# A change to a kernel

A Trainium2 kernel in Tile. Each change is traced through the code before it is run; then its result is given, and at the end why.

## The inputs

From the reference program:

~~~python
D_MODEL = 1024
BATCH = 1
SEQ = 256
DEPTH = 1
HEAD_DIM = 64
SB_HEADS = 6
NSA_HEADS = 6
NSA_KV_GROUPS = 2
NSA_GROUP = NSA_HEADS // NSA_KV_GROUPS
MEM_HEADS = 4
MEM_TOKENS = 256
N_BRANCHES = 3
SB_W = SB_HEADS * HEAD_DIM
NSA_W = NSA_HEADS * HEAD_DIM
NSA_KV_W = NSA_KV_GROUPS * HEAD_DIM
MEM_W = MEM_HEADS * HEAD_DIM
IN_WIDTHS = (SB_W, SB_W, SB_W, NSA_W, 6 * NSA_KV_W, NSA_HEADS * 3, MEM_W, N_BRANCHES * D_MODEL)
IN_DIM = sum(IN_WIDTHS)
SB_Q_BLOCK = 128
NSA_Q_BLOCK = 64
CMP_LEN = 32
CMP_STRIDE = 16
SEL_BLOCK = 64
N_SELECT = 16
WINDOW = 512
FORCED_SCORE = 1e4
PEER_HEADS = 8
PEER_N_KEYS = 128
PEER_N_EXPERTS = PEER_N_KEYS * PEER_N_KEYS
PEER_QUERY_DIM = 256
PEER_TOPK = 16
PEER_T_BLOCK = 32
RMS_EPS = 1e-6
NEG_INF = -1e30
kernel_name = 'hybrid_sb_nsa_mem_peer_block'
_drawn_inputs = setup_inputs
def setup_inputs(seed: int = 0) -> dict:
    key = jax.random.key(seed)
    ks = jax.random.split(key, 24)
    f32 = jnp.float32
    L, D = DEPTH, D_MODEL
    half = PEER_QUERY_DIM // 2
    def nrm(k, shape, scale):
        return jax.random.normal(k, shape, f32) * scale
    return {
        'x': nrm(ks[0], (BATCH, SEQ, D), 1.0),
        'mem': nrm(ks[1], (BATCH, MEM_TOKENS, D), 1.0),
        'mix_norm_g': 1.0 + nrm(ks[2], (L, D), 0.02),
        'mem_norm_g': 1.0 + nrm(ks[3], (L, D), 0.02),
        'w_in': nrm(ks[4], (L, D, IN_DIM), D ** -0.5),
        'b_merge': nrm(ks[5], (L, N_BRANCHES * D), 0.02),
        'cmp_pe_k': nrm(ks[6], (L, CMP_LEN, HEAD_DIM), 0.02),
        'cmp_pe_v': nrm(ks[7], (L, CMP_LEN, HEAD_DIM), 0.02),
        'cmp_w_k': nrm(ks[8], (L, CMP_LEN, HEAD_DIM, HEAD_DIM), (CMP_LEN * HEAD_DIM) ** -0.5),
        'cmp_w_v': nrm(ks[9], (L, CMP_LEN, HEAD_DIM, HEAD_DIM), (CMP_LEN * HEAD_DIM) ** -0.5),
        'w_mem_kv': nrm(ks[10], (L, D, 2 * MEM_W), D ** -0.5),
        'w_sb_br': nrm(ks[11], (L, SB_W, D), SB_W ** -0.5),
        'w_nsa_br': nrm(ks[12], (L, NSA_W, D), NSA_W ** -0.5),
        'w_mem_br': nrm(ks[13], (L, MEM_W, D), MEM_W ** -0.5),
        'w_out': nrm(ks[14], (L, D, D), D ** -0.5),
        'ffn_norm_g': 1.0 + nrm(ks[15], (L, D), 0.02),
        'peer_w_q': nrm(ks[16], (L, D, PEER_HEADS * PEER_QUERY_DIM), D ** -0.5),
        'peer_subkeys': nrm(ks[17], (L, PEER_HEADS, 2, PEER_N_KEYS, half), half ** -0.5),
        'peer_u': nrm(ks[18], (L, PEER_N_EXPERTS, D), D ** -0.5),
        'peer_v': nrm(ks[19], (L, PEER_N_EXPERTS, D), 0.3),
        'final_norm_g': 1.0 + nrm(ks[20], (D,), 0.02),
    }
def setup_inputs(seed=0):
    import zlib
    import numpy as np
    out = dict(_drawn_inputs(seed))
    spreads = {}
    factors = {'mix_norm_g': 3.171,
     'mem_norm_g': 8.0,
     'b_merge': 6.228,
     'cmp_pe_k': 64.0,
     'cmp_pe_v': 38.474,
     'ffn_norm_g': 18.704,
     'final_norm_g': 8.7}
    for name, (base, spread) in spreads.items():
        noise = np.random.default_rng([zlib.crc32(name.encode()), seed]).standard_normal(out[name].shape)
        drawn = base * np.exp(spread * noise) if base else spread * noise
        out[name] = __import__('jax').numpy.asarray(drawn.astype(out[name].dtype))
    for name, factor in factors.items():
        out[name] = (out[name] * factor).astype(out[name].dtype)
    return out
~~~

## The kernel

This version passes the check below. Parts that the changes do not touch are left out, as marked.

~~~python
from contextlib import ExitStack
import numpy as np
import concourse.bass as bass
import concourse.tile as tile
from concourse import mybir
from concourse._compat import with_exitstack
from concourse.masks import make_identity
F32 = mybir.dt.float32
F32R = mybir.dt.float32r
BF = mybir.dt.bfloat16
F16 = mybir.dt.float16
I32 = mybir.dt.int32
U32 = mybir.dt.uint32
AF = mybir.ActivationFunctionType
OP = mybir.AluOpType
AX = mybir.AxisListType
PSUM = bass.MemoryType.PSUM
T = 256
D = 1024
NEG = -1e30
EPS = 1e-6
SLOPES = [float(np.float32(2.0 ** (-8.0 * (h + 1) / 6))) for h in range(6)]
GSCALE = 32768.0
N_W = 82
GH = 64
N_WARM = 12
RAW_BUFS = 3
S_BUFS = 3
@with_exitstack
def hybrid_block(ctx, tc, xt, memt, wst, cmpw, subk, cols, cpe, fng, ut, vt, out):
    nc = tc.nc
    const = ctx.enter_context(tc.tile_pool(name="const", bufs=1))
    big = ctx.enter_context(tc.tile_pool(name="big", bufs=1))
    hb = ExitStack()
    hbp = hb.enter_context(tc.tile_pool(name="hbp", bufs=1, side="right"))
    rawp = ctx.enter_context(tc.tile_pool(name="rawp", bufs=RAW_BUFS))
    sp1 = ctx.enter_context(tc.tile_pool(name="sp1", bufs=S_BUFS))
    sp2 = ctx.enter_context(tc.tile_pool(name="sp2", bufs=S_BUFS))
    psj = ctx.enter_context(tc.tile_pool(name="psj", bufs=2, space=PSUM))
    ctx.enter_context(tc.manual_schedule())
    raws = {}
    nc.scalar.preload_act_table_set("natural_log_exp_and_others")
    def load_raw(r):
        kind, i = raw_list[r]
        t = rawp.tile([128, 2, 1024], F32, name="raw")
        src = {"w": wst, "u": ut, "v": vt}[kind]
        nc.sync.dma_start(t, src[2 * i:2 * i + 2].rearrange("n p c -> p n c"))
        raws[r] = t
    raw_list = [("w", i) for i in range(N_W // 2)]
    job_raw = {}
    for r, (kind, i) in enumerate(raw_list):
        job_raw[kind, i] = r
    u_order = uv_order()
    for kind, i in u_order:
        if i % 2 == 0:
            job_raw[kind, i // 2] = len(raw_list)
            raw_list.append((kind, i // 2))
    pa = ExitStack()
    pA = pa.enter_context(tc.tile_pool(name="pA", bufs=1))
    wk = pa.enter_context(tc.tile_pool(name="wk", bufs=2))
    psa = pa.enter_context(tc.tile_pool(name="psa", bufs=1, space=PSUM))
    xT = pA.tile([128, 8, T], F32, name="xT")
    cc = const.tile([128, 48], F32, name="cc")
    nc.scalar.dma_start(cc, cols)
    next_raw = [0]
    def prefetch(n):
        while next_raw[0] < min(n, len(raw_list)):
            load_raw(next_raw[0])
            next_raw[0] += 1
    nc.sync.dma_start(xT[:, 0:2], xt[:, 0:2])
    raw0 = rawp.tile([128, 2, 1024], F32, name="raw")
    raws[0] = raw0
    nc.sync.dma_start(raw0[:, 0], wst[0])
    nc.sync.dma_start(xT[:, 2:5], xt[:, 2:5])
    nc.sync.dma_start(xT[:, 5:8], xt[:, 5:8])
    nc.sync.dma_start(raw0[:, 1], wst[1])
    next_raw[0] = 1
    prefetch(2)
    mT = big.tile([128, 8, T], F32, name="x2")
    warm = const.tile([128, 512], BF, name="warm")
    nc.vector.memset(warm, 0.0)
    pw = psa.tile([128, 512], F32, name="av")
    for _ in range(N_WARM):
        nc.tensor.matmul(pw, warm[:, 0:128], warm, start=True, stop=True)
    g_mix, g_mem, g_ffn, b_mrg = cc[:, 0:8], cc[:, 8:16], cc[:, 16:24], cc[:, 24:48]
    ident = const.tile([128, 128], F32, name="ident")
    make_identity(nc, ident)
    ones = const.tile([128, 128], F32, name="ones")
    nc.gpsimd.memset(ones, 1.0)
    nhalf = const.tile([128, 2], F32, name="nhalf")
    nc.gpsimd.memset(nhalf, -0.5)
    sqx = pA.tile([128, 8, T], F32, name="nat")
    for k in range(8):
        nc.gpsimd.tensor_tensor(sqx[:, k], xT[:, k], xT[:, k], op=OP.mult)
    nones = pA.tile([128, 128], F32, name="nones")
    nlow = pA.tile([128, 128], F32, name="nlow")
    identb = pA.tile([128, 128], BF, name="identb")
    zb = pA.tile([128, 128], F32, name="zb")
    mskf = pA.tile([128, 128], F32, name="mskf")
    mskb = pA.tile([128, 128], BF, name="mskb")
    dist = pA.tile([128, T], F32, name="dist")
    abias = pA.tile([128, 6, T], F32, name="abias")
    distc = pA.tile([128, 2, 16], F32, name="distc")
    cbias = pA.tile([128, 2, 3, 2, 16], F32, name="cbias")
    rowok = pA.tile([128, 2], F32, name="rowok")
    def late_consts():
        nc.gpsimd.memset(nones, -1.0)
        nc.gpsimd.affine_select(nlow, nones, pattern=[[-1, 128]], compare_op=OP.is_ge, fill=0.0,
                                base=0, channel_multiplier=1)
        nc.vector.tensor_copy(identb, ident)
        nc.gpsimd.memset(zb, 0.0)
        nc.gpsimd.affine_select(mskf, zb, pattern=[[1, 128]], compare_op=OP.is_gt, fill=NEG,
                                base=0, channel_multiplier=-1)
        nc.vector.tensor_copy(mskb, mskf)
        nc.gpsimd.iota(dist, pattern=[[-1, T]], base=128, channel_multiplier=1,
                       allow_small_or_imprecise_dtypes=True)
        nc.gpsimd.iota(distc, pattern=[[128, 2], [-16, 16]], base=-31, channel_multiplier=1,
                       allow_small_or_imprecise_dtypes=True)
        for h in range(6):
            nc.vector.tensor_scalar(abias[:, h], dist, -SLOPES[h], None, op0=OP.mult)
            nc.gpsimd.affine_select(abias[:, h], abias[:, h], pattern=[[-1, T]], compare_op=OP.is_ge,
                                    fill=NEG, base=128, channel_multiplier=1)
        for qt in range(2):
            for a in range(3):
                for g in range(2):
                    nc.vector.tensor_scalar(cbias[:, qt, a, g], distc[:, qt], -SLOPES[a + 3 * g], None,
                                            op0=OP.mult)
            c = cbias[:, qt].rearrange("p a g n -> p (a g) n")
            nc.gpsimd.affine_select(c, c, pattern=[[0, 6], [-16, 16]], compare_op=OP.is_ge, fill=NEG,
                                    base=128 * qt - 31, channel_multiplier=1)
        nc.gpsimd.memset(cbias[:, :, :, :, 15:16], NEG)
        nc.gpsimd.memset(rowok, 1.0)
        nc.gpsimd.affine_select(rowok[:, 0:1], rowok[:, 0:1], pattern=[[0, 1]], compare_op=OP.is_ge,
                                fill=0.0, base=-31, channel_multiplier=1)
    s1, s2 = {}, {}
    n_split = [0]
    def split(key, parts=1):
        kind, i = key
        r = raws[job_raw[kind, i // 2]]
        a = sp1.tile([128, 1024], F32R, name="s1")
        b = sp2.tile([128, 1024], F32R, name="s2")
        src = r[:, i % 2]
        eng = nc.gpsimd if on_pool(key) else nc.vector
        w = 1024 // parts
        for n in range(parts):
            c = slice(n * w, n * w + w)
            nc.scalar.activation(a[:, c], src[:, c], AF.Copy)
            eng.tensor_tensor(b[:, c], src[:, c], a[:, c].bitcast(F32), op=OP.subtract)
        s1[key], s2[key] = a, b
    def hsplit(dst1, dst2, src, g):
        nc.scalar.activation(dst1, src, AF.Copy, scale=g)
        nc.vector.scalar_tensor_tensor(dst2, src, g, dst1.bitcast(F32), op0=OP.mult, op1=OP.subtract)
    def ssq(ps, d, sq):
        for t in range(2):
            nc.tensor.matmul(ps[:, t:t + 1], sq[:, t * 128:t * 128 + 128], ones[:, 0:1],
                             start=(d == 0 and t == 0), stop=True, skip_group_check=True)
    def rms_a(ps, name):
        rs = const.tile([128, 2], F32, name=name + "r")
        nc.vector.tensor_scalar(rs, ps, 1.0 / D, EPS, op0=OP.mult, op1=OP.add)
        nc.gpsimd.tensor_tensor(rs, rs, nhalf, op=OP.pow)
        dg = wk.tile([128, 2, 128], F32, name="diag", tag="w1", bufs=4)
        for t in range(2):
            nc.vector.tensor_scalar(dg[:, t], ident, rs[:, t:t + 1], None, op0=OP.mult)
        return rs, dg
    def rms_b(rs, dg, name):
        rb = wk.tile([128, T], F32, name="rmb", tag="w1", bufs=4) if name == "rm" else \
            big.tile([128, T], F32, name=name + "b")
        p = psa.tile([128, T], F32, name="pt", bufs=2)
        nc.tensor.matmul(p, ones, dg.rearrange("p a b -> p (a b)"), start=True, stop=True)
        nc.vector.tensor_copy(rb, p)
        return rs, rb
    def mm3(dst, l1, l2, r1, r2, first, last):
        nc.tensor.matmul(dst, l1, r1, start=first, stop=False)
        nc.tensor.matmul(dst, l1, r2, start=False, stop=False)
        nc.tensor.matmul(dst, l2, r1, start=False, stop=last)
    order = [("w", i) for i in range(N_W)] + list(u_order)
    pos = {k: n for n, k in enumerate(order)}
    done_split = [0]
    LOOK = 2
    waiting = []
    def defer(k, fn, pre=False):
        waiting.append([k, fn, pre])
    def run_deferred(all_=False, pre=False):
        for w in [w for w in waiting if all_ or w[2] == pre]:
            w[0] -= 1
            if w[0] <= 0 or all_:
                waiting.remove(w)
                w[1]()
    def ahead(key):
        run_deferred(pre=True)
        ahead_split(key)
        run_deferred()
    def ahead_split(key):
        n = pos[key] + LOOK
        while done_split[0] <= min(n, len(order) - 1):
            k = order[done_split[0]]
            r = job_raw[k[0], k[1] // 2]
            prefetch(r + 1)
            split(k)
            done_split[0] += 1
            nxt = done_split[0]
            if nxt < len(order):
                prefetch(job_raw[order[nxt][0], order[nxt][1] // 2] + 1)
        prefetch(min(len(raw_list), job_raw[order[min(n, len(order) - 1)][0], order[min(n, len(order) - 1)][1] // 2] + RAW_BUFS - 1))
    hA1 = big.tile([128, 8, T], F32R, name="hA1")
    hA2 = big.tile([128, 8, T], F32R, name="hA2")
    for k in range(2):
        hsplit(hA1[:, k], hA2[:, k], xT[:, k], g_mix[:, k:k + 1])
    split(order[0], 2)
    done_split[0] = 1
    for k in range(2, 8):
        hsplit(hA1[:, k], hA2[:, k], xT[:, k], g_mix[:, k:k + 1])
    def t_job(i, h1, h2, evac, zb=False):
        key = ("w", i)
        ahead(key)
        a = s1[key].rearrange("p (k c) -> p k c", k=8)
        b = s2[key].rearrange("p (k c) -> p k c", k=8)
        p = psa.tile([128, T], F32, name="z", bufs=3) if zb else psj.tile([128, T], F32, name="pj")
        for k in range(8):
            mm3(p, a[:, k], b[:, k], h1[:, k], h2[:, k], k == 0, k == 7)
        if evac is not None:
            evac(p)
        return p
    def n_jobs(i0, n, kper, width, h1, h2, evac):
        ps = [psj.tile([128, width], F32, name="pj") for _ in range(2)]
        for n_ in range(n):
            key = ("w", i0 + n_)
            ahead(key)
            ks = list(range(n_ * kper, min(8, (n_ + 1) * kper)))
            a = s1[key][:, :kper * width].rearrange("p (k c) -> p k c", k=kper)
            b = s2[key][:, :kper * width].rearrange("p (k c) -> p k c", k=kper)
            for t in range(2):
                for k in ks:
                    kk = k - n_ * kper
                    ts = slice(t * 128, (t + 1) * 128)
                    mm3(ps[t], h1[:, k, ts], h2[:, k, ts], a[:, kk], b[:, kk], k == 0, k == 7)
                if n_ == n - 1:
                    evac(ps[t], t)
            tick()
    steps, ran, now = [], {}, [0]
    def step(name, fn, deps, cost=1):
        steps.append((name, fn, deps, cost))
    def did(name):
        ran[name] = now[0]
    def tick(limit=1):
        now[0] += 1
        n = 0
        for st in list(steps):
            name, fn, deps, cost = st
            if n + cost > limit:
                continue
            if all(d in ran and now[0] - ran[d] >= k for d, k in deps):
                fn()
                ran[name] = now[0]
                steps.remove(st)
                n += cost
    rmsx, rmsm = [], []
    def get_rms():
        return rmsx
    def ev_q(dst):
        def f(p):
            rs, rb = get_rms()
            nc.vector.scalar_tensor_tensor(dst, p, 0.125, rb, op0=OP.mult, op1=OP.mult)
        return f
    def ev_k(dst, which=None):
        def f(p):
            rs, rb = which() if which else get_rms()
            nc.vector.tensor_tensor(dst, p, rb, op=OP.mult)
        return f
    sbq = [pA.tile([128, T], F32, name=f"sbq{i}") for i in range(3)]
    sbk = [pA.tile([128, T], F32, name=f"sbk{i}") for i in range(3)]
    sbv = pA.tile([128, 2, 384], F32, name="sbv")
    nq = [pA.tile([128, T], F32, name=f"nq{i}") for i in range(3)]
    nk = [pA.tile([128, T], F32, name=f"nk{i}") for i in range(2)]
    ck = pA.tile([128, T], F32, name="ck")
    cv = pA.tile([128, T], F32, name="cv")
    nv = pA.tile([128, 2, 256], F32, name="nv")
    gate = pA.tile([128, 2, 3, 3, 2], F32, name="gate")
    mq = [pA.tile([128, T], F32, name=f"mq{i}") for i in range(2)]
    mk = [pA.tile([128, T], F32, name=f"mk{i}") for i in range(2)]
    mv = pA.tile([128, 2, 256], F32, name="mv")
    at1 = pA.tile([128, 8, T], F32R, name="at1")
    at2 = pA.tile([128, 8, T], F32R, name="at2")
    zt, at = {}, {}
    def sb_scores(h):
        pr, hs = h // 2, slice((h % 2) * 64, (h % 2) * 64 + 64)
        z = psa.tile([128, 384], F32, name=("z", "pt")[h % 2], bufs=(3, 2)[h % 2])
        zt[h] = z
        q, k = sbq[pr][hs], sbk[pr][hs]
        nc.tensor.matmul(z[:, 0:256], k[:, 0:128], q, start=True, stop=True)
        nc.tensor.matmul(z[:, 256:384], k[:, 128:256], q[:, 128:256], start=False, stop=True,
                         skip_group_check=True)
        e = wk.tile([128, 384], F32, name="e", tag="w2", bufs=5)
        zt[h, "sp"] = e
        def f1_():
            nc.scalar.activation(e, z, AF.Abs)
            nc.scalar.activation(e, e, AF.Exp, scale=-1.0)
            nc.scalar.activation(e, e, AF.Ln, bias=1.0)
        def f2_():
            nc.vector.scalar_tensor_tensor(e, z, 0.0, e, op0=OP.max, op1=OP.add)
            for c in (0, 256):
                nc.gpsimd.affine_select(e[:, c:c + 128], e[:, c:c + 128], pattern=[[1, 128]],
                                        compare_op=OP.is_gt, fill=0.0, base=0, channel_multiplier=-1)
        defer(1, f1_)
        defer(2, f2_)
    def sb_sums(h):
        z, sp = zt[h], zt[h, "sp"]
        kw = dict(start=False, skip_group_check=True)
        nc.tensor.matmul(z[:, 0:256], nlow, sp[:, 0:256], stop=True, **kw)
        nc.tensor.matmul(z[:, 128:256], nones, sp[:, 256:384], stop=True, **kw)
        nc.tensor.matmul(z[:, 256:384], nlow, sp[:, 256:384], stop=True, **kw)
        nc.tensor.matmul(z[:, 0:128], identb, mskb, stop=True, **kw)
        nc.tensor.matmul(z[:, 256:384], identb, mskb, stop=True, **kw)
        if h % 2 == 0:
            at[h // 2] = wk.tile([128, 2, 384], F32, name="sba", tag="w4", bufs=3)
        a = at[h // 2]
        defer(1, lambda: nc.scalar.activation(a[:, h % 2], z, AF.Exp))
    def out_split(i, p):
        def f():
            for s in range(2):
                r = slice(s * 64, s * 64 + 64)
                nc.scalar.activation(at1[r, i], p[r, s], AF.Copy)
                nc.vector.tensor_tensor(at2[r, i], p[r, s], at1[r, i].bitcast(F32), op=OP.subtract)
        defer(1, f)
    def sb_out(pr):
        p = psa.tile([128, 2, T], F32, name="av")
        cs = slice(pr * 128, pr * 128 + 128)
        a = at[pr]
        nc.tensor.matmul(p, sbv[:, 0, cs], a[:, :, 0:256], start=True, stop=True)
        nc.tensor.matmul(p[:, :, 128:256], sbv[:, 1, cs], a[:, :, 256:384], start=False, stop=True,
                         skip_group_check=True)
        out_split(pr, p)
    cs_ = {}
    def cmp_shift(which):
        src = ck if which == 0 else cv
        if which == 0:
            cs_["kb"] = pA.tile([128, 2, 2, T], F32, name="nat")
# ... lines 338 to 347 left out
    def cmp_shift2(which):
        kb = cs_["kb", which]
        pe = cpet[:, which]
        for rows, g in ((slice(64, 128), 0), (slice(0, 64), 1)):
            v = kb[rows, g, 0:240].rearrange("p (n l) -> p n l", l=16)
            nc.vector.tensor_tensor(v, v, pe[rows, None, :].to_broadcast([64, 15, 16]), op=OP.add)
    def cmp_mm(which):
        kb = cs_["kb", which]
        w = cw[which].rearrange("p (b c) -> p b c", c=128)
        p = psa.tile([128, 2, 15], F32, name="pt", bufs=2)
        for l in range(16):
            nc.tensor.matmul(p, w[:, l], kb[:, :, l:240:16], start=(l == 0), stop=(l == 15))
        if which == 0:
            load_cw(1)
            t = pA.tile([128, 2, 16], F32, name="kct")
# ... lines 363 to 367 left out
        else:
            t = wk.tile([128, 3, 2, 16], F32, name="vct", bufs=1)
# ... lines 370 to 374 left out
    def cmp_vt():
        t = cs_["vct"]
        pv = psa.tile([96, 128], F32, name="pt", bufs=2)
        nc.tensor.transpose(pv, t.rearrange("p a g n -> p (a g n)"), ident)
        vb = pA.tile([96, 3, 128], F32, name="vb")
        nc.gpsimd.memset(vb, 0.0)
        for a in range(3):
            nc.vector.tensor_copy(vb[a * 32:a * 32 + 32, a], pv[a * 32:a * 32 + 32])
        cs_["vb"] = vb
    def cmp_scores():
        p = psa.tile([128, 2, 3, 32], F32, name="pt", bufs=2)
# ... lines 386 to 389 left out
        s = wk.tile([128, 12, 16], F32, name="cs", bufs=1)
        nc.vector.tensor_tensor(s, p.rearrange("p q a (g n) -> p (q a g) n", g=2),
                                cbias.rearrange("p q a g n -> p (q a g) n"), op=OP.add)
        m = wk.tile([128, 3, 12], F32, name="cm", bufs=1)
# ... lines 394 to 397 left out
        def f2_():
            nc.vector.tensor_reduce(m[:, 1], s, axis=AX.X, op=OP.add)
            nc.vector.reciprocal(m[:, 2], m[:, 1])
            for qt in range(2):
                nc.vector.scalar_tensor_tensor(
                    m[:, 2, qt * 6:qt * 6 + 6], gate[:, qt, 0].rearrange("p a g -> p (a g)"),
                    rowok[:, qt:qt + 1], m[:, 2, qt * 6:qt * 6 + 6], op0=OP.mult, op1=OP.mult)
            nc.vector.tensor_tensor(s, s, m[:, 2, :, None].to_broadcast([128, 12, 16]), op=OP.mult)
        defer(2, f2_)
    def cmp_t():
        s = cs_["pc"].rearrange("p (q b) n -> p q (b n)", q=2)
        p = psa.tile([96, 2, 128], F32, name="pt", bufs=2)
        for qt in range(2):
            nc.tensor.transpose(p[:, qt], s[:, qt], ident)
        t = pA.tile([96, T], F32, name="pct")
        defer(1, lambda: nc.scalar.activation(t, p.rearrange("p a b -> p (a b)"), AF.Copy))
        cs_["pct"] = t
    P = {}
    def nsa_s(a, qt):
        n = 128 * (qt + 1)
        pt = wk.tile([128, 2, 2, n], F32, name=f"np{qt}", tag=("w2", "w4")[qt], bufs=(5, 3)[qt])
        P[a, qt] = pt
        st = wk.tile([128, 3, 2, 2], F32, name="nst", bufs=3)
        zs = [psa.tile([128, 2, n], F32, name="z", bufs=3) for _ in range(2)]
# ... lines 422 to 432 left out
        def f():
            for g in range(2):
                for br in range(2):
                    nc.scalar.activation(pt[:, g, br], pt[:, g, br], AF.Exp, bias=st[:, 0, g, br:br + 1],
                                         accum_out=st[:, 1, g, br:br + 1])
        defer(1, f)
        defer(2, lambda: nsa_n(a, qt), True)
    def nsa_n(a, qt):
        st, pt = P[a, qt, "st"], P[a, qt]
        nc.vector.reciprocal(st[:, 2], st[:, 1])
        nc.vector.tensor_tensor(st[:, 2], st[:, 2], gate[:, qt, 1:3, a].rearrange("p b g -> p g b"),
                                op=OP.mult)
        for g in range(2):
            for br in range(2):
                nc.vector.tensor_scalar(pt[:, g, br], pt[:, g, br], st[:, 2, g, br:br + 1], None, op0=OP.mult)
    def nsa_t(a, br):
        p0 = psa.tile([128, 2, 256], F32, name="pt", bufs=2)
# ... lines 450 to 452 left out
        t0 = wk.tile([128, 2, 256], F32, name="pT0", tag="w2", bufs=5)
        defer(1, lambda: nc.scalar.activation(t0, p0, AF.Copy))
        p1 = psa.tile([128, 2, 128], F32, name="z", bufs=3)
        for g in range(2):
            nc.tensor.transpose(p1[:, g], P[a, 1][:, g, br, 128:256], ident)
        t1 = wk.tile([128, 2, 128], F32, name="pT1", tag="w1", bufs=4)
        defer(1, lambda: nc.vector.tensor_copy(t1, p1))
        P["T", a, br] = (t0, t1)
    def nsa_av(a):
        p = psa.tile([128, 2, T], F32, name="av")
        for br in range(2):
            t0, t1 = P["T", a, br]
            c = slice(br * 128, br * 128 + 128)
            nc.tensor.matmul(p, nv[:, 0, c], t0, start=(br == 0), stop=True, skip_group_check=True)
            nc.tensor.matmul(p[:, :, 128:256], nv[:, 1, c], t1, start=False, stop=True, skip_group_check=True)
        for s in range(2):
            nc.tensor.matmul(p[:, s], cs_["vb"][:, a], cs_["pct"], start=False, stop=True, skip_group_check=True)
        out_split(3 + a, p)
    def mem_s(m, qt):
        z = [psa.tile([128, 256], F32, name="z", bufs=3) for _ in range(2)]
# ... lines 473 to 475 left out
        st = wk.tile([128, 3, 2], F32, name="mst", bufs=3)
        pt = wk.tile([128, 2, 256], F32, name="mp", tag="w2", bufs=5)
# ... lines 478 to 481 left out
        def f1_():
            for s in range(2):
                nc.scalar.activation(pt[:, s], z[s], AF.Exp, bias=st[:, 0, s:s + 1],
                                     accum_out=st[:, 1, s:s + 1])
        def f2_():
            nc.vector.reciprocal(st[:, 2], st[:, 1])
            for s in range(2):
                nc.vector.tensor_scalar(pt[:, s], pt[:, s], st[:, 2, s:s + 1], None, op0=OP.mult)
        defer(1, f1_)
        defer(2, f2_)
    def mem_t(m, kt):
        p = psa.tile([128, 2, 256], F32, name="pt", bufs=2)
        for s in range(2):
            for qt in range(2):
                nc.tensor.transpose(p[:, s, qt * 128:qt * 128 + 128],
                                    P["m", m, qt][:, s, kt * 128:kt * 128 + 128], ident)
        t = wk.tile([128, 2, 256], F32, name="pT0", tag="w2", bufs=5)
        defer(1, lambda: nc.scalar.activation(t, p, AF.Copy))
        P["mT", m, kt] = t
    def mem_av(m):
        p = psa.tile([128, 2, T], F32, name="av")
        for kt in range(2):
            nc.tensor.matmul(p, mv[:, kt, m * 128:m * 128 + 128], P["mT", m, kt], start=(kt == 0),
                             stop=(kt == 1))
        out_split(6 + m, p)
    for h in range(6):
        step(f"sbs{h}", lambda h=h: sb_scores(h), [("sb", 1)] + ([(f"sbm{h - 4}", 1)] if h > 3 else []))
        step(f"sbm{h}", lambda h=h: sb_sums(h), [(f"sbs{h}", 3)])
        if h % 2:
            step(f"sbo{h // 2}", lambda h=h: sb_out(h // 2), [(f"sbm{h}", 2), ("sbv", 1)])
    for m in range(2):
        for qt in range(2):
            step(f"ms{m}{qt}", lambda m=m, qt=qt: mem_s(m, qt),
                 [("mem", 1), ("sbm4", 0)] + ([("mt01", 0)] if m else []))
        for kt in range(2):
            step(f"mt{m}{kt}", lambda m=m, kt=kt: mem_t(m, kt), [(f"ms{m}0", 3), (f"ms{m}1", 3), ("sbm5", 0)])
        step(f"mo{m}", lambda m=m: mem_av(m), [(f"mt{m}0", 2), (f"mt{m}1", 2), ("sbo2", 0)])
    for w in range(2):
        step(f"ch{w}", lambda w=w: cmp_shift(w), [("ckv", 1)], 0)
        step(f"ci{w}", lambda w=w: cmp_shift2(w), [(f"ch{w}", 2)], 0)
        step(f"cm{w}", lambda w=w: cmp_mm(w), [(f"ci{w}", 1)] + ([("cm0", 3)] if w else []))
    step("cv", cmp_vt, [("cm1", 1)], 0)
    step("cs", cmp_scores, [("cm0", 1), ("nv", 1)])
    step("ct", cmp_t, [("cs", 3)], 0)
    for a in range(3):
        for qt in (1, 0):
            step(f"ns{a}{qt}", lambda a=a, qt=qt: nsa_s(a, qt),
                 [("nsa", 1), ("mt11", 0)])
        for br in range(2):
            step(f"nt{a}{br}", lambda a=a, br=br: nsa_t(a, br), [(f"ns{a}1", 3), (f"ns{a}0", 3), ("nv", 1)])
        step(f"no{a}", lambda a=a: nsa_av(a), [(f"nt{a}0", 2), (f"nt{a}1", 2), ("ct", 2), ("cv", 1)])
    pz = [t_job(i, hA1, hA2, None, True) for i in range(2)]
    ps = psa.tile([128, 2], F32, name="pt", bufs=2)
    for k in range(8):
        ssq(ps, k, sqx[:, k])
    ra = rms_a(ps, "rx")
    pz.append(t_job(2, hA1, hA2, None, True))
    rmsx.extend(rms_b(*ra, "rx"))
    for i in range(3):
        ev_k(sbk[i])(pz[i])
    nc.sync.dma_start(mT, memt)
    sqm = pA.tile([128, 8, T], F32, name="nat")
    for i in range(3):
        t_job(3 + i, hA1, hA2, ev_q(sbq[i]))
        if i == 0:
            late_consts()
    did("sb")
    def sq_mem(k):
        nc.gpsimd.tensor_tensor(sqm[:, k], mT[:, k], mT[:, k], op=OP.mult)
        if k:
            nc.gpsimd.tensor_tensor(sqm[:, k], sqm[:, k], sqm[:, k - 1], op=OP.add)
    for k in range(8):
        defer(1 + k * 5 // 8, lambda k=k: sq_mem(k))
    cw = {}
    def load_cw(i):
        cw[i] = pA.tile([128, 2048], F32, name="cw")
        nc.gpsimd.dma_start(cw[i], cmpw[i])
    cpet = pA.tile([128, 2, 16], F32, name="cpet")
    nc.gpsimd.dma_start(cpet, cpe)
    load_cw(0)
    def ev_sbv(p, t):
        nc.scalar.activation(sbv[:, t], p, AF.Copy, scale=get_rms()[0][:, t:t + 1])
    n_jobs(6, 4, 2, 384, hA1, hA2, ev_sbv)
    did("sbv")
    hB1 = hbp.tile([128, 8, T], F32R, name="hB1")
    hB2 = hbp.tile([128, 8, T], F32R, name="hB2")
    for i in range(2):
        t_job(10 + i, hA1, hA2, ev_q(mq[i]))
        for k in range(4 * i, 4 * i + 4):
            hsplit(hB1[:, k], hB2[:, k], mT[:, k], g_mem[:, k:k + 1])
        tick()
    ps = psa.tile([128, 2], F32, name="pt", bufs=2)
    ssq(ps, 0, sqm[:, 7])
    ra = rms_a(ps, "rm")
    p0 = t_job(12, hB1, hB2, None)
    tick()
    rmsm.extend(rms_b(*ra, "rm"))
    ev_k(mk[0], lambda: rmsm)(p0)
    t_job(13, hB1, hB2, ev_k(mk[1], lambda: rmsm))
    tick()
    def ev_mv(p, t):
        nc.scalar.activation(mv[:, t], p, AF.Copy, scale=rmsm[0][:, t:t + 1])
    n_jobs(14, 2, 4, 256, hB1, hB2, ev_mv)
    did("mem")
    for i in range(2):
        t_job(16 + i, hA1, hA2, ev_k((ck, cv)[i]))
        tick()
    did("ckv")
    for i in range(3):
        t_job(18 + i, hA1, hA2, ev_q(nq[i]))
        tick()
    for i in range(2):
        t_job(21 + i, hA1, hA2, ev_k(nk[i]))
        tick()
    did("nsa")
    def ev_nv(p, t):
        rs = get_rms()[0]
        nc.scalar.activation(nv[:, t], p[:, 0:256], AF.Copy, scale=rs[:, t:t + 1])
        gt = gate[:, t].rearrange("p b a g -> p (b a g)")
        nc.scalar.activation(gt, p[:, 256:274], AF.Copy, scale=rs[:, t:t + 1])
        nc.scalar.activation(gt, gt, AF.Exp, scale=-1.0)
        nc.scalar.activation(gt, gt, AF.Ln, bias=1.0)
        nc.scalar.activation(gt, gt, AF.Exp, scale=-1.0)
    n_jobs(23, 3, 3, 274, hA1, hA2, ev_nv)
    did("nv")
    def ev_sig(j, b):
        def f(p):
            s = sig[b][:, j]
            nc.vector.tensor_tensor(s, p, get_rms()[1], op=OP.mult)
            def g_():
                nc.scalar.activation(s, s, AF.Exp, scale=-1.0, bias=nbm[:, b * 8 + j:b * 8 + j + 1])
                nc.scalar.activation(s, s, AF.Ln, bias=1.0)
                nc.scalar.activation(s, s, AF.Exp, scale=-1.0)
            defer(1, g_)
        return f
    nbm = const.tile([128, 24], F32, name="nbm")
    nc.vector.tensor_scalar(nbm, b_mrg, -1.0, None, op0=OP.mult)
    sig = {}
    for i in range(24):
        b = (1, 0, 2)[i // 8]
        if i % 8 == 0:
            sig[b] = (pA, big, pA)[b].tile([128, 8, T], F32, name=("nat", "x2", "cw")[b])
        t_job(26 + i, hA1, hA2, ev_sig(i % 8, b))
        tick(1 + (i in (10, 13)))
        if DBGS:
            print("merge", i, [x[0] for x in steps])
    sk = big.tile([128, 16, 128], F32, name="sk")
    nc.sync.dma_start(sk, subk)
    while steps:
        tick(2)
        run_deferred(pre=True)
        run_deferred()
    run_deferred(True)
    m1 = big.tile([128, 8, T], F32R, name="hA1")
    m2 = big.tile([128, 8, T], F32R, name="hA2")
    def m_tail(j, t2, eng):
        nc.scalar.activation(m1[:, j], t2, AF.Copy)
        eng.tensor_tensor(m2[:, j], t2, m1[:, j].bitcast(F32), op=OP.subtract)
    prev = None
    for j in range(8):
        key = ("w", 50 + j)
        ahead(key)
        if prev is not None:
            m_tail(j - 1, prev, nc.gpsimd)
        a = s1[key].rearrange("p (k c) -> p k c", k=8)
        b = s2[key].rearrange("p (k c) -> p k c", k=8)
        p01 = psj.tile([128, 2, T], F32, name="pj")
        p2 = psa.tile([128, T], F32, name="z", bufs=3)
        for dst, ks in ((p01[:, 0], range(0, 3)), (p2, range(6, 8)), (p01[:, 1], range(3, 6))):
            for k in ks:
                mm3(dst, a[:, k], b[:, k], at1[:, k], at2[:, k], k == ks[0], k == ks[-1])
        t01 = wk.tile([128, 2, T], F32, name="t01", tag="w2", bufs=5)
        t2 = wk.tile([128, T], F32, name="t2", tag="w1", bufs=4)
        eng = nc.vector if j == 7 else nc.gpsimd
        nc.vector.tensor_tensor(t01[:, 0], p01[:, 0], sig[0][:, j], op=OP.mult)
        nc.vector.tensor_tensor(t2, p2, sig[2][:, j], op=OP.mult)
        eng.tensor_tensor(t2, t2, t01[:, 0], op=OP.add)
        nc.vector.tensor_tensor(t01[:, 1], p01[:, 1], sig[1][:, j], op=OP.mult)
        eng.tensor_tensor(t2, t2, t01[:, 1], op=OP.add)
        prev = t2
    m_tail(7, prev, nc.vector)
    x2 = big.tile([128, 8, T], F32, name="x2")
    f1 = hbp.tile([128, 8, T], F32R, name="hB1")
    f2 = hbp.tile([128, 8, T], F32R, name="hB2")
    pend, evs = [], []
    for d in range(8):
        def ev(p, d=d):
            nc.vector.tensor_tensor(x2[:, d], p, xT[:, d], op=OP.add)
            if d < 7:
                defer(1, lambda: hsplit(f1[:, d], f2[:, d], x2[:, d], g_ffn[:, d:d + 1]))
            else:
                hsplit(f1[:, d], f2[:, d], x2[:, d], g_ffn[:, d:d + 1])
            sq = wk.tile([128, T], F32, name="sq", tag="w1", bufs=4)
            nc.gpsimd.tensor_tensor(sq, x2[:, d], x2[:, d], op=OP.mult)
            if d:
                nc.gpsimd.tensor_tensor(sq, sq, pend.pop(0), op=OP.add)
            pend.append(sq)
        evs.append(ev)
    for i in range(2):
        key = ("w", 58 + i)
        ahead(key)
        evs[i].p = psa.tile([128, T], F32, name="z", bufs=3)
    for ks in (range(0, 7), range(7, 8)):
        for i in range(2):
            a = s1["w", 58 + i].rearrange("p (k c) -> p k c", k=8)
            b = s2["w", 58 + i].rearrange("p (k c) -> p k c", k=8)
            for k in ks:
                mm3(evs[i].p, a[:, k], b[:, k], m1[:, k], m2[:, k], k == 0, k == 7)
            if 7 in ks:
                evs[i](evs[i].p)
    for d in range(2, 8):
        t_job(58 + d, m1, m2, evs[d])
    h1 = big.tile([128, 8, T], F32R, name="hA1")
    h2 = big.tile([128, 8, T], F32R, name="hA2")
    rmsf = []
    qt_ = {}
    def ev_pq(i):
        def f(p):
            qt_[i] = big.tile([128, T], F32, name=("pq0", "pq1", "rxb")[i]) if i < 3 else \
                sel.tile([128, T], F32, name=f"pq{i % 3}")
            nc.vector.tensor_tensor(qt_[i], p, rmsf[1], op=OP.mult)
        return f
    p0 = t_job(66, f1, f2, None, True)
    pss = psa.tile([128, 2], F32, name="pt", bufs=2)
    ssq(pss, 0, pend.pop(0))
    ra = rms_a(pss, "rf")
    p1 = t_job(67, f1, f2, None, True)
    p2 = t_job(68, f1, f2, None, True)
    rmsf.extend(rms_b(*ra, "rf"))
    ev_pq(0)(p0)
    ev_pq(1)(p1)
    ev_pq(2)(p2)
    if DEBUG:
        nc.sync.dma_start(out[0], x2)
        nc.sync.dma_start(out[1], at1.bitcast(F32))
        nc.sync.dma_start(out[2], at2.bitcast(F32))
        pa.close()
        hb.close()
        return
    def norm_h(d):
        tmp = sel.tile([128, T], F32, name=f"hn{d % 2}")
        nc.vector.scalar_tensor_tensor(tmp, x2[:, d], g_ffn[:, d:d + 1], rmsf[1], op0=OP.mult, op1=OP.mult)
        nc.scalar.activation(h1[:, d], tmp, AF.Copy)
        nc.gpsimd.tensor_tensor(h2[:, d], tmp, h1[:, d].bitcast(F32), op=OP.subtract)
    pa.close()
    ring = ctx.enter_context(tc.tile_pool(name="ring", bufs=1))
    pso = ctx.enter_context(tc.tile_pool(name="pso", bufs=1, space=PSUM))
    psg = ctx.enter_context(tc.tile_pool(name="psg", bufs=2, space=PSUM))
    RA = ring.tile([128, 32, T], F32, name="RA")
    RB = ring.tile([128, 32, T], F32, name="RB")
    io4 = ring.tile([128, 128, 4], F16, name="io4")
    nc.gpsimd.iota(io4, pattern=[[1, 128], [0, 4]], base=0, channel_multiplier=0,
                   allow_small_or_imprecise_dtypes=True)
    se = ExitStack()
    sel = se.enter_context(tc.tile_pool(name="sel", bufs=1, side="right"))
    sc = [sel.tile([128, 16, 128], F32, name=f"sc{t}") for t in range(2)]
    pg = {}
    def scores(i):
        if i % 4 == 0:
            for t in range(2):
                pg[t] = psg.tile([128, 4, 128], F32, name="pg")
        for t in range(2):
            nc.tensor.matmul(pg[t][:, i % 4], qt_[i][:, t * 128:t * 128 + 128], sk[:, i], start=True, stop=True)
        if i % 4 == 3:
            for t in range(2):
                nc.scalar.activation(sc[t][:, i - 3:i + 1], pg[t], AF.Copy)
            for ii in range(i - 3, i + 1):
                for t in range(2):
                    bg2.append((1.4, lambda ii=ii, t=t: top_keys(t, ii)))
    bg2 = []
    debt = [0.0]
    def tick2(budget):
        debt[0] += budget
        while bg2 and bg2[0][0] <= debt[0]:
            c, f = bg2.pop(0)
            debt[0] -= c
            f()
        if not bg2:
            debt[0] = 0.0
    tv = [sel.tile([128, 16, 16], F32, name=f"tv{t}") for t in range(2)]
    ti = [sel.tile([128, 16, 16], U32, name=f"ti{t}") for t in range(2)]
    def top16(vals, idx, src):
        nc.vector.max(vals[:, 0:8], src)
        nc.vector.max_index(idx[:, 0:8], vals[:, 0:8], src)
        nc.vector.match_replace(src, vals[:, 0:8], src, -3.0e38)
        nc.vector.max(vals[:, 8:16], src)
        nc.vector.max_index(idx[:, 8:16], vals[:, 8:16], src)
    def top_keys(t, i):
        top16(tv[t][:, i], ti[t][:, i], sc[t][:, i])
    io16 = sel.tile([128, 16], F16, name="io16")
    nc.gpsimd.iota(io16, pattern=[[1, 16]], base=0, channel_multiplier=0, allow_small_or_imprecise_dtypes=True)
    gt = big.tile([128, 4, T], F16, name="sk")
    sd = {}
    def sel_a(t):
        c = sel.tile([128, 8, 16, 16], F32, name="cand", tag="cand")
        sd["c", t] = c
        a = tv[t].rearrange("p (h s) k -> p h s k", s=2)
        for h in range(8):
            nc.vector.tensor_tensor(c[:, h], a[:, h, 0, :, None].to_broadcast([128, 16, 16]),
                                    a[:, h, 1, None, :].to_broadcast([128, 16, 16]), op=OP.add)
        sd["bv", t] = sel.tile([128, 8, 16], F32, name=f"bv{t}")
        sd["bi", t] = sel.tile([128, 8, 16], U32, name=f"bi{t}")
    def sel_b(t, h):
        top16(sd["bv", t][:, h], sd["bi", t][:, h], sd["c", t][:, h].rearrange("p a b -> p (a b)"))
    def sel_c(t):
        bv, bi = sd["bv", t], sd["bi", t]
        mx = sel.tile([128, 8], F32, name=f"mx{t}")
        nc.vector.tensor_copy(mx, bv[:, :, 0])
        nc.vector.tensor_tensor(bv, bv, mx[:, :, None].to_broadcast([128, 8, 16]), op=OP.subtract)
        sd["mx", t] = mx
    def sel_x():
        for t in range(2):
            nc.scalar.activation(sd["bv", t], sd["bv", t], AF.Exp)
    def sel_c2(t):
        bv, bi, mx = sd["bv", t], sd["bi", t], sd["mx", t]
        nc.vector.tensor_reduce(mx, bv, axis=AX.X, op=OP.add)
        nc.vector.reciprocal(mx, mx)
        nc.vector.tensor_scalar(mx, mx, GSCALE, None, op0=OP.mult)
        nc.vector.tensor_tensor(bv, bv, mx[:, :, None].to_broadcast([128, 8, 16]), op=OP.mult)
        pp = sel.tile([128, 2, 8, 16], U32, name="pp")
        nc.vector.tensor_scalar(pp[:, 0], bi, 4, None, op0=OP.logical_shift_right)
        nc.vector.tensor_scalar(pp[:, 1], bi, 15, None, op0=OP.bitwise_and)
        pf = sel.tile([128, 2, 8, 16], F16, name="pf")
        nc.vector.tensor_copy(pf, pp)
        sd["pf", t] = pf
        tf = sel.tile([128, 16, 16], F16, name="tf")
        nc.vector.tensor_copy(tf, ti[t])
        sd["tf", t] = tf
    def sel_d(t, s, h0):
        if h0 == 0:
            sd["eq"] = sel.tile([128, 8, 16, 16], F16, name="eq", tag="cand")
        eq = sd["eq"]
        pf = sd["pf", t][:, s]
        tf = sd["tf", t].rearrange("p (h s) k -> p h s k", s=2)[:, :, s]
        for h in range(h0, h0 + 2):
            nc.vector.tensor_tensor(eq[:, h], pf[:, h, :, None].to_broadcast([128, 16, 16]),
                                    io16[:, None, :].to_broadcast([128, 16, 16]), op=OP.is_equal)
            nc.vector.tensor_tensor(eq[:, h], eq[:, h], tf[:, h, None, :].to_broadcast([128, 16, 16]),
                                    op=OP.mult)
    def sel_d2(t, s):
        r = sel.tile([128, 8, 16], F32, name=f"r{t}{s}")
        nc.vector.tensor_reduce(r, sd["eq"], axis=AX.X, op=OP.add)
        sd["r", t, s] = r
    def sel_e(t):
        p = psg.tile([128, 3, 128], F32, name="pg")
        for n, src in enumerate((sd["r", t, 0], sd["r", t, 1], sd["bv", t])):
            nc.tensor.transpose(p[:, n], src.rearrange("p h k -> p (h k)"), ident)
        c = slice(t * 128, t * 128 + 128)
        nc.scalar.activation(gt[:, 0:3, c], p, AF.Copy)
        nc.vector.tensor_tensor(gt[:, 3, c], p[:, 2], gt[:, 2, c], op=OP.subtract)
# ... lines 832 to 842 left out
    slots = {}
    def slot(i):
        if 32 <= i < 64:
            return RB[:, i - 32]
        if 64 <= i < 96:
            return slots["RC"][:, i - 64]
        return RA[:, i % 32]
    def u_job(i):
# ... lines 851 to 854 left out
        p = psj.tile([128, T], F32, name="pj")
# ... lines 856 to 859 left out
        else:
            t = gp.tile([128, T], F32, name="ga")
# ... lines 862 to 864 left out
    def v_split(i):
        w1 = gp.tile([128, T], F32R, name="w1", bufs=3)
        w2 = gp.tile([128, T], F32R, name="w2", bufs=3)
        nc.scalar.activation(w1, slot(i), AF.Copy)
        nc.vector.tensor_tensor(w2, slot(i), w1.bitcast(F32), op=OP.subtract)
        ws[i] = (w1, w2)
    po = [[pso.tile([128, 512], F32, name=f"po{t}{c}") for c in range(2)] for t in range(2)]
    def add_x2():
        for t in range(2):
            for d in range(8):
                nc.tensor.matmul(po[t][d // 4][:, d % 4 * 128:d % 4 * 128 + 128], x2[:, d, t * 128:t * 128 + 128],
                                 ident, start=(d % 4 == 0), stop=False, skip_group_check=True)
    def v_job(i, last=False):
        key = ("v", i)
        if i not in ws:
            v_split(i)
        ahead(key)
        if i + 1 not in ws and i + 1 < 128 and i != 63:
            v_split(i + 1)
        for t in range(2):
            v_mm(i, t, last)
    def v_mm(i, t, last=False):
        w1, w2 = ws[i]
        a, b = s1["v", i], s2["v", i]
        tsl = slice(t * 128, t * 128 + 128)
        for l, r in ((w1, a), (w1, b), (w2, a)):
            for c in range(2):
                nc.tensor.matmul(po[t][c], l[:, tsl], r[:, c * 512:c * 512 + 512], start=False,
                                 stop=(last and l is w2), skip_group_check=True)
    def g_prep(half, q):
        if q >= 32:
            return
        oj = gp.tile([128, 2, 128, 4], F16, name="oj")
        oi = gp.tile([128, 2, GH, 4], F16, name="oi")
        gi = gp.tile([128, 2, 2, GH, 4], F16, name="gi")
# ... lines 900 to 908 left out
    def g_mm(half, q):
        oj, gi = gs.pop((half, q))
        p = psg.tile([128, 8, GH], F32, name="pg")
        for k in range(8):
            for s in range(2):
                nc.tensor.matmul(p[:, k], oj[:, k // 4, :, k % 4], gi[:, s, k // 4, :, k % 4],
                                 start=(s == 0), stop=(s == 1))
        gs["p", half, q] = p
    def g_apply(half, q):
# ... lines 918 to 921 left out
        for n in range(2):
            src = pv[:, n * 32:n * 32 + 32]
            if half == 0:
                dst = (RA, RB)[n][:, :, c]
            else:
                dst = (slots["RC"], RA)[n][:, :, c]
            if half == 1 and n == 1:
                nc.vector.tensor_scalar(dst, src, 1.0 / GSCALE, None, op0=OP.mult)
            else:
                nc.vector.scalar_tensor_tensor(dst, src, 1.0 / GSCALE, dst, op0=OP.mult, op1=OP.mult)
    fs = const.tile([128, 2, 4], F32, name="fs")
    def finish(t):
        o = ring.tile([128, D], F32, name=("RA", "RB")[t])
        nc.scalar.activation(o[:, 0:512], po[t][0], AF.Square, accum_out=fs[:, t, 0:1])
        nc.scalar.activation(o[:, 512:1024], po[t][1], AF.Square, accum_out=fs[:, t, 1:2])
        nc.vector.tensor_scalar(fs[:, t, 2:3], fs[:, t, 0:1], 1.0 / D, EPS, op0=OP.mult, op1=OP.add)
        nc.vector.scalar_tensor_tensor(fs[:, t, 2:3], fs[:, t, 1:2], 1.0 / D, fs[:, t, 2:3], op0=OP.mult, op1=OP.add)
        nc.gpsimd.tensor_tensor(fs[:, t, 3:4], fs[:, t, 2:3], nhalf[:, 0:1], op=OP.pow)
        for c in range(2):
            cs = slice(c * 512, c * 512 + 512)
            nc.vector.scalar_tensor_tensor(o[:, cs], po[t][c], fs[:, t, 3:4], fg[:, cs], op0=OP.mult, op1=OP.mult)
            (nc.sync, nc.scalar)[c].dma_start(out[0, t * 128:t * 128 + 128, cs], o[:, cs])
    first = True
    for i in range(64):
        u_job(i)
        if first:
# ... lines 948 to 956 left out
            for t in range(2):
                bg2.append((9.0 if t == 0 else 2.5, lambda t=t: sel_c2(t)))
                for s in range(2):
                    for h in range(0, 8, 2):
# ... lines 961 to 970 left out
    gp = ctx.enter_context(tc.tile_pool(name="gp", bufs=2))
    fg = gp.tile([128, D], F32, name="fg", bufs=1)
    nc.gpsimd.dma_start(fg, bass.AP(tensor=fng.tensor, offset=fng.offset, ap=[[0, 128], [1, D]]))
    rc = ctx.enter_context(tc.tile_pool(name="rc", bufs=1))
    slots["RC"] = rc.tile([128, 32, T], F32, name="RC")
    g_prep(0, 0)
    q = 0
    for i in range(30):
        u_job(64 + i)
        for _ in range(2 if i in (10, 20) else 1):
            g_prep(0, q + 1)
            g_mm(0, q)
# ... lines 983 to 1013 left out
DEBUG = False
DBGS = False
def uv_order():
    o = [("u", i) for i in range(96)] + [("v", i) for i in range(64)]
    for i in range(32):
        o += [("u", 96 + i), ("v", 64 + i)]
    return o + [("v", 96 + i) for i in range(32)]
def on_pool(key):
    kind, i = key
    if kind == "w":
        return i >= 68 and i % 2 == 0
    if kind == "u":
        return (i % 4 != 3 if i < 48 else i % 2 == 0) if i < 64 else i < 96
    if kind == "v":
        return 32 <= i < 96
    return False
def host(inputs):
# ... lines 1031 to 1033 left out
    def tcols(w, cols):
        a = w[:, cols]
        pieces.append(a.reshape(8, 128, 128).transpose(1, 0, 2).reshape(128, 1024))
    def ncols(w, cols, kper):
        a = w[:, cols]
        n = a.shape[1]
        for k0 in range(0, 8, kper):
            b = a[k0 * 128:(k0 + kper) * 128].reshape(-1, 128, n).transpose(1, 0, 2).reshape(128, -1)
            pieces.append(np.concatenate([b, np.zeros((128, 1024 - b.shape[1]), b.dtype)], 1))
# ... lines 1043 to 1071 left out
    for i in range(16):
        tcols(f["peer_w_q"][0], i * 128 + r(128))
    wst = np.stack(pieces)
    assert len(wst) == N_W, len(wst)
    x, mem = f["x"][0], f["mem"][0]
    tr = lambda a: a.T.reshape(8, 128, T).transpose(1, 0, 2)
# ... lines 1078 to 1082 left out
    return {
        "xt": tr(x), "memt": tr(mem), "wst": wst, "cmpw": cw,
        "subk": f["peer_subkeys"][0].reshape(16, 128, 128).transpose(2, 0, 1),
        "cols": np.concatenate([col(f["mix_norm_g"][0]), col(f["mem_norm_g"][0]), col(f["ffn_norm_g"][0]),
# ... lines 1087 to 1091 left out
_INS = ["xt", "memt", "wst", "cmpw", "subk", "cols", "cpe", "fng", "ut", "vt"]
_OUTS = [((1, T, D), "float32")]
def kernel(**inputs):
# ... lines 1095 to 1099 left out
    for name in _INS:
        a = np.ascontiguousarray(laid[name])
        arrays[f"in_{name}_dram"] = a
        args.append(nc.dram_tensor(f"in_{name}_dram", a.shape, mybir.dt.from_np(a.dtype), kind="ExternalInput").ap())
    for i, (shape, dtype) in enumerate(_OUTS):
        args.append(nc.dram_tensor(f"out_{i}_dram", shape, mybir.dt.from_np(np.dtype(dtype)), kind="ExternalOutput").ap())
# ... lines 1106 to 1110 left out
~~~

## The check

Each version is built for the chip and then run in the instruction-level simulator with its race detector on. The run must end, and the outputs must be finite and agree with the reference within bounds. A version can fail by a data race, a semaphore race, a deadlock, NaN or inf, wrong values, a read of memory that it has not written, or a refusal by the build. The simulator fills memory that was never written with NaN and refuses most reads of bytes that still belong to an earlier tile. Tile gives a tile its slot at its first write; tiles of one tag take their slots in the order in which the code first writes them, while other ready work may be reordered; a deadlock over slots is found when the kernel is built.

## Change 1, to the kernel above

~~~diff
--- before.py
+++ after.py
@@ -75,7 +75,11 @@
     nc.sync.dma_start(xT[:, 5:8], xt[:, 5:8])
     nc.sync.dma_start(raw0[:, 1], wst[1])
     next_raw[0] = 1
-    prefetch(2)
+    raw1 = rawp.tile([128, 2, 1024], F32, name="raw")
+    raws[1] = raw1
+    for i in range(2):
+        nc.sync.dma_start(raw1[:, i], wst[2 + i])
+    next_raw[0] = 2
     mT = big.tile([128, 8, T], F32, name="x2")
     warm = const.tile([128, 512], BF, name="warm")
     nc.vector.memset(warm, 0.0)
@@ -196,7 +200,7 @@
             k = order[done_split[0]]
             r = job_raw[k[0], k[1] // 2]
             prefetch(r + 1)
-            split(k)
+            split(k, 2 if k == ("w", 1) else 1)
             done_split[0] += 1
             nxt = done_split[0]
             if nxt < len(order):
@@ -622,7 +626,7 @@
         if i % 8 == 0:
             sig[b] = (pA, big, pA)[b].tile([128, 8, T], F32, name=("nat", "x2", "cw")[b])
         t_job(26 + i, hA1, hA2, ev_sig(i % 8, b))
-        tick(1 + (i in (10, 13)))
+        tick(1 + (i > 9))
         if DBGS:
             print("merge", i, [x[0] for x in steps])
     sk = big.tile([128, 16, 128], F32, name="sk")
@@ -681,7 +685,7 @@
         key = ("w", 58 + i)
         ahead(key)
         evs[i].p = psa.tile([128, T], F32, name="z", bufs=3)
-    for ks in (range(0, 7), range(7, 8)):
+    for ks in (range(0, 6), range(6, 8)):
         for i in range(2):
             a = s1["w", 58 + i].rearrange("p (k c) -> p k c", k=8)
             b = s2["w", 58 + i].rearrange("p (k c) -> p k c", k=8)
~~~

### Trace

1. The diff, hunk by hunk.
   - Prologue: raw tile 1 (tag `raw`, RAW_BUFS = 3) is filled by two DMAs from `wst[2]` and `wst[3]`, and `next_raw` becomes 2.
   - `ahead_split`: the split of `("w", 1)` runs in two column halves of tags `s1`, `s2`.
   - Merge loop: `tick(1 + (i > 9))` gives limit 2 for i = 10..23, where before only 10 and 13 had it. It touches the step order and the tags `z`, `pt`, `av`, `w1`, `w2`, `w4`, `nst`.
   - Jobs 58 and 59: the k ranges become 0..5 and 6..7 over two `z` banks, reading `m1`, `m2`.

2. Does raw 1 get the same bytes? `load_raw(1)` reads `src[2:4]` as "n p c -> p n c"; the new loop writes `raw1[:, 0]` from `wst[2]` and `raw1[:, 1]` from `wst[3]`. The destinations are disjoint and cover the tile. `next_raw[0] = 2` equals the value after `prefetch(2)`. Closed.

3. Is the split in halves complete? `w = 512`, columns 0:512 and 512:1024. Each half of `b` reads only the same half of `a`. Key `("w", 1)` uses `raws[0]`, slice 1, filled by the earlier DMA. ScalarE and VectorE operands are in SBUF, as with the call `split(order[0], 2)`. Closed.

4. Are the new k ranges right? For each i, k = 0 has `first` true and k = 7 has `last` true; each k runs once. `7 in ks` holds only for range(6, 8), so evacuation follows k = 7. The two groups use separate `z` tiles. m1[:, 6] comes from `m_tail(6, ...)` in the j = 7 trip. Closed.

5. Tick times. `did("sb")` is at 0. Four ticks reach 4 (`sbv`), then `mem` at 10, `ckv` at 12, `nsa` at 17, `nv` at 20. Merge trip i is tick 21 + i.
   By hand: sbs0, sbs1, sbs2 at 1, 2, 3; sbm0, sbm1, sbm2 at 4, 5, 6; sbo0 7; sbs3 8; sbs4 9; sbs5 10; sbm3 11; sbm4 12; sbo1 13; sbm5 14; ms00 15; sbo2 16; ms01 17; cm0 18; mt00 20; mt01 21; ms10 22; mo0 23; ms11 24; cm1 25; cs 26; mt10 27; mt11 28; ns01 and ct 29; mo1 30.
   At tick 31 (i = 10) both versions run ns00 and ns11.

6. Tick 32 (i = 11) is the first difference. The old limit 1 runs ns10. The new limit 2 runs ns10 and also ns21, whose dependencies `("nsa", 1), ("mt11", 0)` are met. Then ns20 is at 33, nt00 and nt01 at 34, nt10 and nt11 at 35, no0 and nt20 at 36, no1 and nt21 at 37, no2 at 39.

7. Do `av` and `pt` fit? At most one `av` falls in any of these ticks, and its `out_split` runs at the next `ahead`. Two `nsa_t` in one tick take two `pt` tiles (bufs 2) and two `z`; ct ran at 29, so no third `pt` joins. Closed.

8. Do the work tags fit? `w4` (3) holds the tiles of ns01, ns11, ns21, the `sba` tiles having been read by tick 16. For `w2` (5), the deferred copies of nt10 and nt11 find P[2, 0] and two older `pT0`, total 5. `w1` (4) then holds four `pT1`, and no0 follows. These close at exactly full.

9. Does `nst` fit, with `bufs=3`? `nsa_n` reads `st` and arrives by `defer(2, lambda: nsa_n(a, qt), True)`. A step in tick t is counted down at the `ahead` of t+1 and runs at the pre pass of the `ahead` before tick t+2. So ns01 of tick 29 has finished before tick 31.
   Ticks 31 and 32 formerly created st for ns00, ns11, ns10: three live.
   Now ns21 makes a fourth in tick 32, while the oldest, ns00's, is last read by its `nsa_n`, issued at the `ahead` before tick 33.

10. When is ns21's `st` first written? The lines 422 to 432 are left out. The printed `f` reads `bias=st[:, 0, g, br:br + 1]`, so st[:, 0] must be filled before `f`. The `z` evidence bears on this: ns00 and ns11 share tick 31 and create four `z` tiles with bufs 3, so their PSUM reads are likely issued inside `nsa_s`, not deferred. A bias prepared in that same body puts the first `st` write inside tick 32.

11. Could the release be hoisted? The code enters `tc.manual_schedule()`, and `nsa_n(0, 0)` on VectorE is emitted after ns21's body. The `st` write of ns21 waits for a slot that this later `nsa_n` frees; `nsa_n` stands behind that write in order. That is a circular wait over the `nst` slots, which is found when the kernel is built.

12. Weighing: hunks 1, 2 and 4 close, and the other tags fit. The fourth live `nst` tile against three slots is reached at i = 11. The remaining doubt is the unprinted place of the first `st` write and the builder's freedom to reorder. The forecast is a deadlock over the `nst` slots, found at the build.

Verdict before the run: it deadlocks (chance of passing: 10 in 100).

### Result

The version deadlocked.

~~~text
DeadlockException: Deadlock detected!
Tile nst_1853 (needed by I-1860, InstCustomDveAnt from kernel.py::433) is waiting for a slot of tag 'nst' (without tag= or offset=, a tile's tag is its name) of pool 'wk' (bufs=3); all of that tag's slots are held by nst_1773, nst_1786, nst_1840.
Tile raw_2126 (needed by I-2127, InstDMACopy from kernel.py::47) is waiting for a slot of tag 'raw' (without tag= or offset=, a tile's tag is its name) of pool 'rawp' (bufs=3); all of that tag's slots are held by raw_1737, raw_1881, raw_2012.
Tile z_1923 (needed by I-1925, InstMatmult from kernel.py::429) is waiting for a slot of tag 'z' (without tag= or offset=, a tile's tag is its name) of pool 'psa' (bufs=3); all of that tag's slots are held by z_1854, z_1855, z_1922.
If the tiles on a line above must be live at the same time, raise bufs= for their tag or give some of them another tag.
  line 1110, in kernel: with tile.TileContext(nc) as tc:
~~~

## Trying a fix

Step 9 found this fault. The waiting tile nst_1853 is the `st` of ns21, which tick 32 adds through `tick(1 + (i > 9))`; the holders nst_1773, nst_1786 and nst_1840 are those of ns00, ns11 and ns10. Four live tiles need four `nst` slots.

~~~diff
--- before.py
+++ after.py
@@ -422,5 +422,5 @@
         pt = wk.tile([128, 2, 2, n], F32, name=f"np{qt}", tag=("w2", "w4")[qt], bufs=(5, 3)[qt])
         P[a, qt] = pt
-        st = wk.tile([128, 3, 2, 2], F32, name="nst", bufs=3)
+        st = wk.tile([128, 3, 2, 2], F32, name="nst", bufs=4)
         zs = [psa.tile([128, 2, n], F32, name="z", bufs=3) for _ in range(2)]
         for br in range(2):
~~~

With four slots, tick 32 fits; before tick 33 the `nsa_n` calls of ns00 and ns11 free two, so ns20 makes three. The `raw` and `z` waits likely stand behind this one. Recounted, `w2` peaks at 5 of 5, `w1` at 4 of 4 and `w4` at 3 of 3. A slot holds 48 bytes per partition, but the printed tiles already nearly fill the 208 KiB, so space is the main doubt, and a small one. Chance of passing: 88 in 100.

The patched version passed the check.

The run confirms that one more `nst` slot removes the deadlock; the patched version was not run on a chip. The patch cures the fault, keeps the whole change and costs one slot of 48 bytes per partition before padding. Keeping limit 1 at i = 11 would, by hand, also serve: ns21 would move to tick 33 beside ns20, three `st` tiles would be live there, and no later step would move. Which step owns which tile id is likely, not printed. No hunk was tested alone.

## Why change 1 failed

The rule that decides comes from the check's text: a tile takes its slot at its first write. Each `st` keeps that slot until `nsa_n` has read it, and `defer(2, lambda: nsa_n(a, qt), True)` puts that read after the whole of the next tick. Two ticks in a row with two `nsa_s` each therefore ask for four slots. Before the change, limit 1 at i = 11 ran one `nsa_s` there and kept the count at three.

On a chip. The build stops while the instructions are being ordered, so no program exists and nothing reaches a chip.

The trace in hindsight. The forecast was right. Step 9 decided it, with the tick table of steps 5 and 6. Recounted, the ticks, the five `w2` tiles, the four `pT1` and the three `w4` tiles agree with the code, and the patched version passed with those tags unchanged. Step 10 rested on left-out lines and inferred an early first write of `st`. The message supports that, since the waiting tile is needed by I-1860, ahead of the next scores' I-1925. It also settles the builder's freedom to reorder, left open in step 12: it did not avoid the cycle. The closings of steps 2, 3 and 4 were not tested on their own, though the patched version, which contains those hunks, passed.

To carry over. When a change raises how many steps a hand-written scheduler may run per tick, list the ticks and count each tag's live tiles up to the deferred call that last reads them, against its `bufs`. A per-step scratch tile such as `st` can run out before the large tiles do.
